# Hybrid attention and SSD block followed by a convolutional feed-forward

A Trainium2 kernel in raw Bass, and a series of changes to it. Each change is traced through the code, then its result is given.

The kernel works on four 128-row token tiles (NT = 4) and runs one program per engine, ordered only by counting semaphores. SP loads weight blocks into two `raw` slots, ACT copies them to a float32r high part in `whi`, DVE subtracts to get the low part in `wlo`, and PE forms three products per block in the eight banks of `ps`. `hi_done`, `lo_done` and `blk_done` hand the two slots on from engine to engine. Attention and SSD groups run in `Fori(0, NG // 2)` loops, two groups per trip, and the merged output, residual and feed-forward phases follow. ACT also takes sums of squares with `accum_out`, Pool turns them into inverse roots, and DVE applies weights and residuals.

## The inputs

The reference program's inputs, by name, type and shape:

~~~text
x: float32 [1, 512, 1024]
positions: int32 [1, 512]
mix_pre_norm: float32 [1, 1024]
w_in: float32 [1, 1024, 8736]
attn_sinks: float32 [1, 16]
ssd_conv_w: float32 [1, 4, 3072]
ssd_conv_b: float32 [1, 3072]
ssd_dt_bias: float32 [1, 32]
ssd_a_log: float32 [1, 32]
ssd_d: float32 [1, 32]
ssd_norm: float32 [1, 2048]
w_attn_out: float32 [1, 1024, 1024]
w_ssd_out: float32 [1, 2048, 1024]
w_out: float32 [1, 1024, 1024]
mix_post_norm: float32 [1, 1024]
ffn_pre_norm: float32 [1, 1024]
w_up: float32 [1, 1024, 5632]
ffn_conv_w: float32 [1, 3, 5632]
ffn_conv_b: float32 [1, 5632]
w_down: float32 [1, 2816, 1024]
ffn_post_norm: float32 [1, 1024]
~~~

## The kernel

This version passes the check below. Parts that the changes do not touch are left out, as marked.

~~~python
from contextlib import ExitStack
import concourse.bass as bass
from concourse import mybir
F32 = mybir.dt.float32
F32R = mybir.dt.float32r
I32 = mybir.dt.int32
ALU = mybir.AluOpType
ACT = mybir.ActivationFunctionType
AX_X = mybir.AxisListType.X
P = 128
EPS = 1e-6
ROPE_THETA = 10000.0
MASKED = -1e30
MAGIC = 1.5 * 2.0 ** 23
TWO_PI = (6.28125, 1.9350051879882812e-03, 3.0199159819567529e-07)
PI = 3.1415925
def hybrid_block(nc, x, positions, mix_pre_norm, w_in, attn_sinks, ssd_conv_w, ssd_conv_b, ssd_dt_bias,
                 ssd_a_log, ssd_d, ssd_norm, w_attn_out, w_ssd_out, w_out, mix_post_norm,
                 ffn_pre_norm, w_up, ffn_conv_w, ffn_conv_b, w_down, ffn_post_norm, out):
    S, D = x.shape[1], x.shape[2]
    NT, KD = S // P, D // P
    NG = 4
    HD, QH = 64, 4
    SH = 8
    QW, KW = QH * HD, HD
    XW = SH * HD
    BLK = 2048
    QKV = QW + 2 * KW + SH
    HALF = HD // 2
    INNER, STATE_W = NG * XW, NG * P
    C_K = NG * QW
    C_V = C_K + NG * KW
    C_Z = C_V + NG * KW
    C_X = C_Z + INNER
    C_B = C_X + INNER
    C_C = C_B + STATE_W
    C_DT = C_C + STATE_W
    C_GA = C_DT + NG * SH
    C_GB = C_GA + D
    FF = w_down.shape[1]
    KF = FF // P
    XT = (INNER + 2 * STATE_W) // P
    KI = INNER // P
    TAPS = ssd_conv_w.shape[1]
    FTAPS = ffn_conv_w.shape[1]
    PER_G = 7
# ... lines 47 to 49 left out
    N_D = N_C2 + 3 * NG
    N_E = N_D + KD // 2
    N_F = N_E + KF
# ... lines 53 to 56 left out
    with ctx:
        def sb(name, shape, dt=F32, where=ctx):
            return where.enter_context(nc.sbuf_tensor(name, shape, dt))
        def sem(name):
            return ctx.enter_context(nc.semaphore(name))
# ... lines 62 to 120 left out
        gctx.close()
        def two(v):
            return v.rearrange("p a b -> p (a b)")
        rhi = sb("rhi", [P, KF, S], F32R)
        rlo = sb("rlo", [P, KF, S], F32R)
        gt = sb("gt", [P, 2, S])
        tga = [gt[:, m, :] for m in range(2)]
        resid = xin
        work = yT[:, 8:16, :]
        squares = [two(oT[:, 4 + 2 * j:6 + 2 * j, :]) for j in range(2)]
        ahead_hi = [two(rhi[:, KF - 8 + 4 * q:KF - 4 + 4 * q, :]) for q in range(2)]
        ahead_lo = [two(rlo[:, KF - 8 + 4 * q:KF - 4 + 4 * q, :]) for q in range(2)]
        normw = oT[:, 0:4, :].rearrange("p a b -> p (a b)").rearrange("p (w d) -> p w d", w=2)
        ps = ctx.enter_context(nc.psum_tensor("ps", [P, 8, 512], F32))
        S_ = {}
        for name in (
            "x_in0", "x_in1", "x_in2", "x_in3", "consts_in", "par_in", "par2_in", "posT_ok", "pool_c", "loaded0", "loaded1", "hi_done", "lo_done", "blk_done",
            "act_chain", "dve_chain", "pool_chain", "xsq", "rstd", "xn", "xT_mm", "u_plain", "uhi_ok", "u_ok", "u2_ok", "yv_zero", "parT_mm", "par_ok",
            "ang_ok", "rope_tab", "params_ok", "hp_ok",
            "qkv_mm", "qkv_sb", "roped", "va_ok", "dtabs", "dtexp", "dt_ok", "decay_mm", "decay_ok",
            "qkT_mm", "qkT_sb", "conv_mm", "tapped", "conv_ok", "tanhed", "silu_ok", "tok_mm", "tok_sb",
            "seg_hi_ok", "seg_lo_ok", "seg_mm", "lexp", "cb_mm", "cbm_ok", "s_mm", "smx", "sexp", "p_ok", "z_mm", "ztanh", "zg_ok",
            "m_ok", "pT_mm", "pT_sb", "y_mm", "y_done", "xdt_ok", "xdtd_ok", "xd_ok", "st_mm", "st_ok", "w_ok", "wsq",
            "yrstd", "yn_ok", "yT_mm", "yT_sb", "o_mm", "o_sb",
# ... lines 145 to 153 left out
        def bank(b, n=512):
            return ps[:, b, 0:n]
        def plain(t):
            return two(work[:, 2 * t:2 * t + 2, :]).rearrange("p (k c) -> p k c", k=KD)
        def tile_done(eng, G, f):
            if f % 2 == 0:
                eng.wait_ge(s["conv_mm"], G * 3 + (f // 2 + 1))
            else:
                eng.wait_ge(s["blk_done"], G * PER_G + (3 + f // 2))
        TOK_BANK = (0, 1, 1, 7, 6)
        def loaded_by(i, q, per=PER_G):
            return 64 * (i * per + q // 2 + 1)
        @block.sync
        def _(sp):
            def put(n, pieces):
                if n >= 2:
                    sp.wait_ge(s["lo_done"], n - 1)
                for dst, src in pieces:
                    sp.dma_start(dst, src).then_inc(loaded[n % 2], 64 // len(pieces))
            def rows_of(w, k0, nk, c0, width):
                return w[k0 * P:(k0 + nk) * P, c0:c0 + width].rearrange("(k p) n -> p k n", p=P)
            for t in range(2):
                sp.dma_start(xin[:, t, :], x2[t * P:(t + 1) * P, :]).then_inc(x_in[t], 16)
            for k in range(TAPS):
                sp.dma_start(prow[k * XT:(k + 1) * XT, 0, :], ssd_conv_w[0, k].rearrange("(t c) -> t c", c=P)).then_inc(s["par_in"], 16)
            at = TAPS * XT
            for v in (ssd_conv_b[0], mix_pre_norm[0]):
                n = v.shape[0] // P
                sp.dma_start(prow[at:at + n, 0, :], v.rearrange("(t c) -> t c", c=P)).then_inc(s["par_in"], 16)
                at += n
            sp.dma_start(posi[:, :], positions[0].rearrange("(t c) -> t c", c=P)).then_inc(s["par_in"], 16)
            for t in range(2, NT):
                sp.dma_start(xin[:, t, :], x2[t * P:(t + 1) * P, :]).then_inc(x_in[t], 16)
            def late_parameters():
                rows = ffn_conv_w[0].rearrange("k (t c) -> (k t) c", c=P)
                sp.dma_start(prow[:, 2, :], rows[0:P]).then_inc(s["par2_in"], 16)
                at = 0
                for v in (ssd_norm[0], ffn_pre_norm[0], ffn_conv_b[0]):
                    n = v.shape[0] // P
                    sp.dma_start(prow[at:at + n, 1, :], v.rearrange("(t c) -> t c", c=P)).then_inc(s["par2_in"], 16)
                    at += n
                sp.dma_start(prow[at:at + FTAPS * 2 * KF - P, 1, :], rows[P:]).then_inc(s["par2_in"], 16)
# ... lines 196 to 218 left out
            def wide(sl):
                return raw[sl].rearrange("p (k n) -> p k n", k=KD)
# ... lines 221 to 228 left out
            for b in range(KD // 2):
                put(N_D + b, [(raw[b % 2].rearrange("p (k n) -> p k n", k=2), rows_of(w_o, 2 * b, 2, 0, D))])
                if b == 0:
                    sp.wait_ge(s["split_lo"], KD + KI)
                    sp.dma_start(resid, x2.rearrange("(t p) d -> p t d", p=P)).then_inc(s["res_in"], 16)
                if b == KD // 2 - 1:
                    sp.wait_ge(s["mg_lo"], KD - 2)
# ... lines 236 to 241 left out
            for t in range(NT - 1):
                sp.wait_ge(s["e_ok"], t + 1)
                sp.dma_start(out2[t * P:(t + 1) * P, :], two(work[:, 2 * t:2 * t + 2, :])).then_inc(s["stored"], 16)
            for h in range(2):
                sp.wait_ge(s["e_ok"], NT + h)
# ... lines 247 to 249 left out
        def _(pool):
            chain = [0]
            def link(ins):
                chain[0] += 1
                ins.then_inc(s["pool_chain"], 1)
                pool.wait_ge(s["pool_chain"], chain[0])
            for t_, v in ((ident, 0.0), (tri, 1.0), (above_f, 1.0)):
                link(pool.memset(t_[:, :], v))
# ... lines 258 to 268 left out
            def inverse_root(dst, ssum, scale, done):
                pool.tensor_scalar(dst, ssum, scale, EPS, ALU.mult, ALU.add).then_inc(s["pool_c"], 1)
                count[0] += 1
                pool.wait_ge(s["pool_c"], count[0])
                pool.tensor_tensor(dst, dst, small[:, 0:1], ALU.pow).then_inc(s[done], 1)
            count = [HALF + 3]
            def root_x(t):
                pool.wait_ge(s["xsq"], t + 1)
                inverse_root(small[:, 8 + t:9 + t], small[:, 4 + t:5 + t], 1.0 / D, "rstd")
            root_x(0)
            root_x(1)
            w0, w1 = tanh_c[:, 0, :], tanh_c[:, 1, :]
            NA = NT * HALF
            r3 = lambda a: a.rearrange("p (t k) -> p t k", t=NT)
            pool.wait_ge(s["posT_ok"], 1)
            link(pool.tensor_tensor(r3(w0[:, 0:NA]), small[:, 12:16].unsqueeze(2).to_broadcast([P, NT, HALF]),
                                    inv[:, :].unsqueeze(1).to_broadcast([P, NT, HALF]), ALU.mult))
            link(pool.tensor_scalar(w1[:, 0:NA], w0[:, 0:NA], 1.0 / 6.283185307179586, MAGIC, ALU.mult, ALU.add))
            link(pool.tensor_scalar(w1[:, 0:NA], w1[:, 0:NA], -MAGIC, None, ALU.add))
            root_x(2)
            for c in TWO_PI:
                link(pool.tensor_scalar(w1[:, NA:2 * NA], w1[:, 0:NA], -c, None, ALU.mult))
                link(pool.tensor_tensor(w0[:, 0:NA], w0[:, 0:NA], w1[:, NA:2 * NA], ALU.add))
                if c == TWO_PI[0]:
                    root_x(3)
            link(pool.tensor_scalar(w0[:, 0:NA], w0[:, 0:NA], PI, -PI, ALU.min, ALU.max))
            link(pool.tensor_scalar(w1[:, 0:NA], w0[:, 0:NA], 0.0, None, ALU.min))
            link(pool.tensor_scalar(w1[:, NA:2 * NA], w0[:, 0:NA], 0.0, None, ALU.max))
            link(pool.tensor_tensor(w1[:, NA:2 * NA], w1[:, NA:2 * NA], w1[:, 0:NA], ALU.subtract))
            pool.tensor_scalar(w0[:, NA:2 * NA], w1[:, NA:2 * NA], -1.0, 1.5707963267948966, ALU.mult, ALU.add).then_inc(s["ang_ok"], 1)
            for t in range(NT):
                pool.wait_ge(s["uhi_ok"], t + 1)
                c = slice(t * P, (t + 1) * P)
                pool.tensor_tensor(ulo[:, KD // 2:, c], plain(t)[:, KD // 2:, :], uhi[:, KD // 2:, c].bitcast(F32),
                                   ALU.subtract).then_inc(s["u2_ok"], 1)
            base = count[0]
            def group(i, p):
                G = i * 2 + p
                def build(t):
                    for q in range(2):
                        a = adt_lo[:, t * SH + 4 * q:t * SH + 4 * q + 4].bitcast(F32)
                        pool.tensor_tensor(seg_lo[:, q, :].rearrange("p (h l) -> p h l", h=4),
                                           tri[:, :].unsqueeze(1).to_broadcast([P, 4, P]),
                                           a.unsqueeze(2).to_broadcast([P, 4, P]), ALU.mult).then_inc(s["seg_lo_ok"], 1)
                pool.wait_ge(s["dt_ok"], G + 1)
                pool.wait_ge(s["seg_mm"], G * 2 * NT)
                build(0)
                view = lambda b: b[:, :].rearrange("p (h d) -> p h d", h=SH)
                bc = lambda a: a.unsqueeze(2).to_broadcast([P, SH, HD])
                for t in range(NT):
                    T = G * NT + t
                    if t < NT - 1:
                        pool.wait_ge(s["seg_mm"], T * 2 + 2)
                        build(t + 1)
                    if t == 0:
# ... lines 324 to 330 left out
                    pool.tensor_tensor(view(xd), x_tok[:, t, :].rearrange("p (h d) -> p h d", h=SH), bc(hpg[:, 2, :]),
                                       ALU.mult).then_inc(s["xd_ok"], 1)
                    pool.wait_ge(s["pool_c"], HALF + 3)
                    pool.wait_ge(s["wsq"], T + 1)
# ... lines 335 to 337 left out
                    pool.wait_ge(s["yn_ok"], T)
                    pool.tensor_tensor(small[:, 17:18], small[:, 20:21], small[:, 0:1], ALU.pow).then_inc(s["yrstd"], 1)
            with pool.Fori(0, NG // 2) as i:
                group(i, 0)
                group(i, 1)
            count[0] = base + NG * NT
            for k in range(KD - 2):
                pool.wait_ge(s["mg_hi"], k + 1)
                pool.tensor_tensor(ulo[:, k, :], oT[:, k, :], uhi[:, k, :].bitcast(F32), ALU.subtract).then_inc(s["mg_lo"], 1)
            for name, t in (("d", 0), ("d", 1), ("h", 0), ("h", 1), ("d", 2), ("h", 2), ("d", 3), ("h", 3)):
                if name == "d":
                    pool.wait_ge(s["d_sq"], t + 1)
                    inverse_root(small[:, 28 + t:29 + t], small[:, 24 + t:25 + t], 1.0 / D, "d_rstd")
                else:
                    pool.wait_ge(s["h_sq"], t + 1)
                    inverse_root(small[:, 36 + t:37 + t], small[:, 32 + t:33 + t], 1.0 / D, "h_rstd")
            for t in range(NT - 1):
                pool.wait_ge(s["e_sq"], t + 1)
                inverse_root(small[:, 48 + t:49 + t], small[:, 40 + t:41 + t], 1.0 / D, "e_rstd")
            c = 48 + NT - 1
            pool.wait_ge(s["e_sq"], NT)
            link(pool.tensor_scalar(small[:, c:c + 1], small[:, 39 + NT:40 + NT], 1.0 / D, EPS, ALU.mult, ALU.add))
            pool.wait_ge(s["e_sq"], NT + 1)
            link(pool.tensor_scalar(small[:, c:c + 1], small[:, 40 + NT:41 + NT], 1.0 / D, small[:, c:c + 1], ALU.mult, ALU.add))
            pool.tensor_tensor(small[:, c:c + 1], small[:, c:c + 1], small[:, 0:1], ALU.pow).then_inc(s["e_rstd"], 1)
        @block.scalar
        def _(act):
            def hi(sl, landed, n_next, width=BLK, into=None):
                act.wait_ge(loaded[sl], landed)
                if n_next is not None:
                    act.wait_ge(s["blk_done"], n_next)
                act.activation(whi[sl][:, 0:width] if into is None else into, raw[sl][:, 0:width], ACT.Copy).then_inc(s["hi_done"], 1)
            def square_x(t):
                act.wait_ge(x_in[t], 16)
                act.activation(junk[:, t * D:(t + 1) * D], xin[:, t, :], ACT.Square,
                               accum_out=small[:, 4 + t:5 + t]).then_inc(s["xsq"], 1)
            def u_hi(t):
                act.wait_ge(s["par_ok"], 2)
                act.wait_ge(s["u_plain"], t + 1)
                act.activation(uhi[:, :, t * P:(t + 1) * P], plain(t), ACT.Copy).then_inc(s["uhi_ok"], 1)
            square_x(0)
            square_x(1)
            act.wait_ge(s["parT_mm"], 2)
            NCP = (TAPS + 1) * XT
            act.activation(par[:, 0, NCP:P], ps[:, 7, NCP:P], ACT.Copy).then_inc(s["par_ok"], 1)
            act.activation(par[:, 0, 0:NCP], ps[:, 7, 0:NCP], ACT.Copy, scale=0.5).then_inc(s["par_ok"], 1)
            act.activation(small[:, 12:16], ps[:, 7, P:P + NT], ACT.Copy).then_inc(s["posT_ok"], 1)
            square_x(2)
            u_hi(0)
            square_x(3)
            hi(0, 64, None, 4 * QKV)
            u_hi(1)
            act.wait_ge(s["parT_mm"], 4)
            act.activation(par[:, 1, 0:KI], ps[:, 3, 0:KI], ACT.Copy, scale=0.5).then_inc(s["par_ok"], 1)
            act.activation(par[:, 1, KI:NR1], ps[:, 3, KI:NR1], ACT.Copy).then_inc(s["par_ok"], 1)
            act.activation(fcw[:, :, :].rearrange("p k t -> p (k t)")[:, 0:P], ps[:, 3, NR1:NR1 + P], ACT.Copy).then_inc(s["par_ok"], 1)
# ... lines 394 to 401 left out
            def group(i, p):
                G = i * 2 + p
                def hi_next(j, width=BLK):
                    q = PER_G * p + j + 1
                    hi(q % 2, loaded_by(i, q), G * PER_G + j, width)
                def tap(f):
                    tile_done(act, G, f)
                    act.activation(conv[:, f, :], bank(4 + f % 4), ACT.Identity, scale=cwg[:, TAPS - 1, f:f + 1],
                                   bias=cwg[:, TAPS, f:f + 1]).then_inc(s["tapped"], 1)
                def tanh(f):
                    act.wait_ge(s["conv_ok"], G * 6 + (f + 1))
                    act.activation(tanh_c[:, f % 2, :], conv[:, f, :], ACT.Tanh).then_inc(s["tanhed"], 1)
                def turn_y(t, first_tile, b):
                    act.activation(yT[:, bass.ds(first_tile, 4), t * P:(t + 1) * P],
                                   bank(b).rearrange("p (f c) -> p f c", f=4), ACT.Copy).then_inc(s["yT_sb"], 1)
                def tok(f):
                    act.wait_ge(s["tok_mm"], G * 5 + (f + 1))
                    if f == 0:
                        act.activation(b_tok[:, :], bank(0), ACT.Copy).then_inc(s["tok_sb"], 1)
                    else:
                        act.activation(x_tok[:, :, (f - 1) * P:f * P], bank(TOK_BANK[f]).rearrange("p (t c) -> p t c", t=NT),
                                       ACT.Copy).then_inc(s["tok_sb"], 1)
                def build(t):
                    for h in range(SH):
                        act.activation(seg_hi[:, h // 4, (h % 4) * P:(h % 4 + 1) * P], tri[:, :], ACT.Copy,
                                       scale=adt_hi[:, t * SH + h:t * SH + h + 1].bitcast(F32)).then_inc(s["seg_hi_ok"], 1)
# ... lines 428 to 454 left out
                act.wait_ge(s["dt_ok"], G + 1)
                act.wait_ge(s["seg_mm"], G * 2 * NT)
                build(0)
                tanh(2)
# ... lines 459 to 471 left out
                tanh(5)
                act.wait_ge(s["xd_ok"], G * NT)
                tok(1)
                for t in range(NT):
                    T = G * NT + t
                    for q in range(2):
                        act.wait_ge(s["seg_mm"], T * 2 + (q + 1))
                        act.wait_ge(s["y_mm"], T)
                        act.activation(decay_m[:, 4 * q:4 * q + 4, :].rearrange("p h l -> p (h l)"), bank(2 + q),
                                       ACT.Exp).then_inc(s["lexp"], 1)
                    def softmax_exp():
                        act.wait_ge(s["smx"], T + 1)
                        pr = probs[:, :, :].rearrange("p h l -> p (h l)")
                        act.activation(pr, pr, ACT.Exp).then_inc(s["sexp"], 1)
                    if t == 0:
                        tok(2)
                        tok(3)
                        tok(4)
                    softmax_exp()
                    if t == NT - 1:
                        hi_next(6, BLK if p else 4 * QKV)
                    if t < NT - 1:
                        act.wait_ge(s["seg_mm"], T * 2 + 2)
                        build(t + 1)
                    if t < NT - 1:
                        act.wait_ge(s["z_mm"], G * (NT - 1) + (t + 1))
                    else:
                        act.wait_ge(s["blk_done"], G * PER_G + PER_G)
                    act.wait_ge(s["zg_ok"], T)
                    act.wait_ge(s["wsq"], T)
# ... lines 502 to 510 left out
                    act.wait_ge(s["w_ok"], T + 1)
                    act.activation(tanh_z[:, :], yv[:, :], ACT.Square, accum_out=small[:, 16:17]).then_inc(s["wsq"], 1)
                hi_next(7, BLK if p else 4 * QKV)
            with act.Fori(0, NG // 2) as i:
# ... lines 515 to 517 left out
            for k in range(KD):
                act.activation(rhi[:, KD + k, :], oT[:, k, :], ACT.Copy).then_inc(s["split_hi"], 1)
            act.wait_ge(s["yT_mm"], NG * NT + 1)
            act.activation(yT[:, KI - 4:KI, (NT - 1) * P:S], bank(7).rearrange("p (f c) -> p f c", f=4), ACT.Copy).then_inc(s["yT_sb"], 1)
            SN = 0
            for k in range(KD):
                act.activation(rhi[:, k, :], yT[:, k, :], ACT.Copy, scale=par[:, 1, SN + k:SN + k + 1]).then_inc(s["split_hi"], 1)
            def gate_a(i, first=False):
                n = i * 2 + N_C1
                if not first:
                    hi(1, 64 * (i + (N_C1 // 2 + 1)), n)
                for m in range(2):
                    if m == 0:
                        act.wait_ge(s["ga_mm"], i + 1)
                    else:
                        act.wait_ge(s["blk_done"], n + 1)
                    act.wait_ge(s["at_ok"], i * 2)
                    act.activation(tga[m], bank(m), ACT.Tanh, scale=0.5).then_inc(s["ga_tanh"], 1)
# ... lines 536 to 539 left out
            act.wait_ge(s["at_ok"], 2 * NG)
            act.wait_ge(s["blk_done"], N_C2)
            for k in range(KD, KI):
                act.activation(rhi[:, k, :], yT[:, k, :], ACT.Copy, scale=par[:, 1, SN + k:SN + k + 1]).then_inc(s["split_hi"], 1)
            with act.Fori(0, NG // 2) as i:
                for q in range(6):
# ... lines 546 to 548 left out
                    if j == 0:
                        for m in range(2):
                            if m == 0:
                                act.wait_ge(s["gb_mm"], i * 2 + (r + 1))
                            else:
                                act.wait_ge(s["blk_done"], n + 1)
                            act.wait_ge(s["so_ok"], i * 4 + 2 * r)
                            act.activation(tga[m], bank(4 + m), ACT.Tanh, scale=0.5).then_inc(s["gb_tanh"], 1)
            act.wait_ge(s["blk_done"], N_D - 2)
            for k in range(KD):
                act.wait_ge(s["so_ok"], k + 1)
                act.activation(uhi[:, k, :], oT[:, k, :], ACT.Copy).then_inc(s["mg_hi"], 1)
            def hi_of(n):
                hi(n % 2, 64 * (n // 2 + 1), n - 1)
            def h_hi(t):
                act.wait_ge(s["h_plain"], t + 1)
                act.activation(uhi[:, :, t * P:(t + 1) * P], plain(t), ACT.Copy).then_inc(s["h_hi"], 1)
            def out_square(t):
                if t < NT - 1:
                    act.wait_ge(s["out_mm"], t + 1)
                else:
                    act.wait_ge(s["blk_done"], N_E)
                if t:
                    act.wait_ge(s["d_sq"], t)
                act.activation(squares[0], two(ps[:, 2 * t:2 * t + 2, :]), ACT.Square,
                               accum_out=small[:, 24 + t:25 + t]).then_inc(s["d_sq"], 1)
            def h_square(t):
                act.wait_ge(s["d_h"], t + 1)
                if t:
                    act.wait_ge(s["h_sq"], t)
                act.activation(squares[1], resid[:, t, :], ACT.Square,
                               accum_out=small[:, 32 + t:33 + t]).then_inc(s["h_sq"], 1)
            def h_norm(t):
                act.wait_ge(s["h_rstd"], t + 1)
                act.activation(two(work[:, 2 * t:2 * t + 2, :]), resid[:, t, :], ACT.Copy,
                               scale=small[:, 36 + t:37 + t]).then_inc(s["hn_ok"], 1)
            for b in range(1, KD // 2):
                hi_of(N_D + b)
# ... lines 587 to 590 left out
            h_square(0)
            h_norm(0)
            h_square(1)
            out_square(2)
            h_norm(1)
            h_hi(0)
            h_square(2)
            h_hi(1)
            out_square(3)
            h_norm(2)
            h_square(3)
            h_norm(3)
            h_hi(2)
            h_hi(3)
            for q in range(2):
                hi(q, 64 * (N_E // 2 + 2), N_E - 1 + q)
            def up(i, first=False):
                for q in range(2):
                    n = i * 2 + (N_E + q)
                    J = i * 2 + q
                    act.wait_ge(s["fpar_ok"], J * 2 + 2)
                    act.wait_ge(s["f_ok"], J)
                    for v in range(2):
                        if v == 0:
                            act.wait_ge(s["up_mm"], J + 1)
                        else:
                            act.wait_ge(s["blk_done"], n + 1)
                        act.activation(work[:, v, :], bank(2 * q + v), ACT.Identity, scale=fpar[:, q, FTAPS - 1, v:v + 1],
                                       bias=fpar[:, q, FTAPS, v:v + 1]).then_inc(s["ftap"], 1)
# ... lines 620 to 626 left out
            with act.Fori(1, KF // 2) as i:
                up(i)
            for b in range(2, KF // 2):
                hi_of(N_F + b)
            for t in range(NT - 1):
                act.wait_ge(s["dn_mm"], t + 1)
                if t:
                    act.wait_ge(s["e_sq"], t)
                act.activation(squares[0], two(ps[:, 2 * t:2 * t + 2, :]), ACT.Square,
                               accum_out=small[:, 40 + t:41 + t]).then_inc(s["e_sq"], 1)
            for h in range(2):
                if h == 0:
                    act.wait_ge(s["dn_mm"], NT)
                else:
                    act.wait_ge(s["blk_done"], N_F + KF // 2)
                act.activation(squares[1][:, 512 * h:512 * h + 512], bank(2 * NT - 2 + h), ACT.Square,
                               accum_out=small[:, 39 + NT + h:40 + NT + h]).then_inc(s["e_sq"], 1)
        @block.vector
        def _(dve):
            links = {"n": 0, "base": 0}
            def link(ins):
                links["n"] += 1
                ins.then_inc(s["dve_chain"], 1)
                dve.wait_ge(s["dve_chain"], links["base"] + links["n"])
            def lo(sl, done, width=BLK, h=None, into=None):
                dve.wait_ge(s["hi_done"], done)
                h = whi[sl][:, 0:width] if h is None else h
                dve.tensor_tensor(wlo[sl][:, 0:width] if into is None else into, raw[sl][:, 0:width], h.bitcast(F32),
                                  ALU.subtract).then_inc(s["lo_done"], 1)
            def heads(a, n, w):
                return a.unsqueeze(2).to_broadcast([P, n, w])
            dve.wait_ge(s["pool_c"], HALF + 3)
            link(dve.tensor_copy(above[:, :], above_f[:, :]))
            link(dve.memset(yv[:, :], 0.0))
            dve.wait_ge(s["par_in"], 16 * 7)
            link(dve.tensor_copy(rtmp[0:NT, 0:P], posi[:, :]))
            def weigh(t, turned, weight, done):
                dve.wait_ge(s[turned], t + 1)
                dve.tensor_tensor(plain(t), two(ps[:, 2 * t:2 * t + 2, :]).rearrange("p (k c) -> p k c", k=KD),
                                  weight.unsqueeze(2).to_broadcast([P, KD, P]), ALU.mult).then_inc(s[done], 1)
            def rest(t, hi_name, done, n=KD):
                dve.wait_ge(s[hi_name], t + 1)
                c = slice(t * P, (t + 1) * P)
                dve.tensor_tensor(ulo[:, 0:n, c], plain(t)[:, 0:n, :], uhi[:, 0:n, c].bitcast(F32), ALU.subtract).then_inc(s[done], 1)
            for t in range(NT + 2):
                if t < NT:
                    dve.wait_ge(s["rstd"], t + 1)
                    dve.tensor_scalar(xin[:, t, :], xin[:, t, :], small[:, 8 + t:9 + t], None, ALU.mult).then_inc(s["xn"], 1)
                if t == NT - 1:
                    lo(0, 1, 4 * QKV)
                if 1 <= t <= NT:
                    dve.wait_ge(s["par_ok"], 1)
                    weigh(t - 1, "xT_mm", par[:, 0, (TAPS + 1) * XT:(TAPS + 1) * XT + KD], "u_plain")
                if t >= 2:
                    rest(t - 2, "uhi_ok", "u_ok", KD // 2)
            lo(1, 2, 4 * QKV)
            dve.wait_ge(s["par_ok"], 5)
            fl = fcw[:, :, :].rearrange("p k t -> p (k t)")
            nb = KI + KD
            link(dve.tensor_copy(fl[:, P:FTAPS * 2 * KF], par[:, 1, nb + 2 * KF:nb + FTAPS * 2 * KF - P + 2 * KF]))
            link(dve.tensor_copy(fl[:, FTAPS * 2 * KF:], par[:, 1, nb:nb + 2 * KF]))
# ... lines 688 to 693 left out
            def group(i, p):
                G = i * 2 + p
                Q0 = PER_G * p
                def lo_next(j, width=BLK):
                    lo((Q0 + j + 1) % 2, G * PER_G + (j + 2), width)
# ... lines 699 to 708 left out
                def silu(f):
                    dve.wait_ge(s["tanhed"], G * 6 + (f + 1))
                    dve.scalar_tensor_tensor(out=conv[:, f, :], in0=tanh_c[:, f % 2, :], scalar=1.0, in1=conv[:, f, :],
                                             op0=ALU.add, op1=ALU.mult).then_inc(s["silu_ok"], 1)
                dve.wait_ge(s["xd_ok"], G * NT)
                cw = par[:, 0, 0:(TAPS + 1) * XT].rearrange("p (k t) -> p k t", k=TAPS + 1)
                dve.tensor_copy(cwg[:, :, 2:6], cw[:, :, bass.ds(G * 4, 4)]).then_inc(s["params_ok"], 1)
# ... lines 716 to 776 left out
                def norm_y(T):
                    dve.wait_ge(s["yrstd"], T + 1)
                    dve.tensor_scalar(yv[:, :], yv[:, :], small[:, 17:18], 0.5, ALU.mult, ALU.mult).then_inc(s["yn_ok"], 1)
                for t in range(NT):
                    T = G * NT + t
                    dve.wait_ge(s["cb_mm"], T + 1)
                    dve.tensor_tensor(cb_m[:, :], bank(6, P), tri[:, :], ALU.mult).then_inc(s["cbm_ok"], 1)
                    def mask_decays(quads):
                        for q in quads:
                            dve.wait_ge(s["lexp"], T * 2 + (q + 1))
                            if q == 0:
                                dve.wait_ge(s["cbm_ok"], T + 1)
                            m = decay_m[:, 4 * q:4 * q + 4, :]
                            dve.tensor_tensor(m, m, cb_m[:, :].unsqueeze(1).to_broadcast([P, 4, P]), ALU.mult).then_inc(s["m_ok"], 1)
                    def times_dt():
                        dve.wait_ge(s["y_mm"], T)
                        if t == 0:
                            dve.wait_ge(s["tok_sb"], G * 5 + 5)
                        dve.tensor_tensor(h8(xdt[:, :]), h8(x_tok[:, t, :]), heads(dt_s[:, t, :], SH, HD), ALU.mult).then_inc(s["xdt_ok"], 1)
# ... lines 796 to 857 left out
            def split_y(k, count):
                dve.wait_ge(s["split_hi"], count)
                dve.scalar_tensor_tensor(out=rlo[:, k, :], in0=yT[:, k, :], scalar=par[:, 1, k:k + 1],
                                         in1=rhi[:, k, :].bitcast(F32), op0=ALU.mult, op1=ALU.subtract).then_inc(s["split_lo"], 1)
            for k in range(KD):
                split_y(k, KD + k + 1)
            def gate_a(i, first=False):
# ... lines 865 to 868 left out
                for m in range(2):
# ... lines 870 to 872 left out
                    else:
                        dve.wait_ge(s["blk_done"], n + 2)
                    dve.scalar_tensor_tensor(out=oT[:, bass.ds(i * 2 + m, 1), :], in0=gt[:, m:m + 1, :], scalar=1.0,
                                             in1=ps[:, 2 + m:3 + m, :], op0=ALU.add, op1=ALU.mult).then_inc(s["at_ok"], 1)
# ... lines 877 to 882 left out
            with dve.Fori(0, NG // 2) as i:
                links["n"], links["base"] = 0, i * 4 + before
                for q in range(6):
# ... lines 886 to 888 left out
                    if j == 2:
                        for m in range(2):
# ... lines 891 to 893 left out
                            else:
                                dve.wait_ge(s["blk_done"], n + 1)
                            link(dve.scalar_tensor_tensor(out=tga[m], in0=tga[m], scalar=1.0, in1=bank(6 + m),
                                                          op0=ALU.add, op1=ALU.mult))
# ... lines 898 to 900 left out
            for k in range(KD - 2, KD):
                dve.wait_ge(s["mg_hi"], k + 1)
                dve.tensor_tensor(ulo[:, k, :], oT[:, k, :], uhi[:, k, :].bitcast(F32), ALU.subtract).then_inc(s["mg_lo2"], 1)
            for b in range(1, KD // 2):
                lo((N_D + b) % 2, N_D + b + 1)
            lo(0, N_E + 1, h=ahead_hi[0], into=ahead_lo[0])
            dve.wait_ge(s["res_in"], 48)
            def out_weighted(t):
                dve.wait_ge(s["d_sq"], t + 1)
                link(dve.tensor_tensor(two(work[:, 2 * t:2 * t + 2, :]), two(ps[:, 2 * t:2 * t + 2, :]), normw[:, 0, :], ALU.mult))
            def residual(t):
                dve.wait_ge(s["d_rstd"], t + 1)
                dve.scalar_tensor_tensor(out=resid[:, t, :], in0=two(work[:, 2 * t:2 * t + 2, :]), scalar=small[:, 28 + t:29 + t],
                                         in1=resid[:, t, :], op0=ALU.mult, op1=ALU.add).then_inc(s["d_h"], 1)
            def weigh_h(t):
                weigh(t, "hT_mm", par[:, 1, KI:KI + KD], "h_plain")
            def rest_h(t):
                rest(t, "h_hi", "h_ok")
# ... lines 919 to 937 left out
            UP_LINKS = 2 * 4
            def up(i, first=False):
                links["n"], links["base"] = 0, i * UP_LINKS + before
                for q in range(2):
                    J = i * 2 + q
                    n = J + N_E
                    for v in range(2):
                        dve.tensor_copy(fpar[:, q, :, v:v + 1], fcw[:, :, bass.ds(J + KF * v, 1)]).then_inc(s["fpar_ok"], 1)
                    for v in range(2):
                        dve.wait_ge(s["ftap"], J * 2 + (v + 1))
# ... lines 948 to 968 left out
                up(i)
            links["n"], links["base"] = before + UP_LINKS * (KF // 2), 0
            for b in range(2, KF // 2):
                lo((N_F + b) % 2, N_F + b + 1)
            for t in range(NT - 1):
                wt = two(work[:, 2 * t:2 * t + 2, :])
                dve.wait_ge(s["e_sq"], t + 1)
                link(dve.tensor_tensor(wt, two(ps[:, 2 * t:2 * t + 2, :]), normw[:, 1, :], ALU.mult))
                dve.wait_ge(s["e_rstd"], t + 1)
                dve.scalar_tensor_tensor(out=wt, in0=wt, scalar=small[:, 48 + t:49 + t], in1=resid[:, t, :],
                                         op0=ALU.mult, op1=ALU.add).then_inc(s["e_ok"], 1)
            t = NT - 1
            for h in range(2):
                dve.wait_ge(s["e_sq"], NT + h)
                link(dve.tensor_tensor(work[:, 2 * t + h, :], bank(2 * t + h), normw[:, 1, 512 * h:512 * h + 512], ALU.mult))
            dve.wait_ge(s["e_rstd"], NT)
            for h in range(2):
                dve.scalar_tensor_tensor(out=work[:, 2 * t + h, :], in0=work[:, 2 * t + h, :], scalar=small[:, 48 + t:49 + t],
                                         in1=resid[:, t, 512 * h:512 * h + 512], op0=ALU.mult, op1=ALU.add).then_inc(s["e_ok"], 1)
        @block.tensor
        def _(pe):
            def tiles(w, k):
                return w.rearrange("p (k n) -> p k n", k=k)
            def features(b, sl, m, acts, first=True, last=True, span=slice(0, S), split=None):
                hi_, lo_ = (tiles(w, KD) for w in split or (whi[sl][:, :], wlo[sl][:, :]))
                for k in range(KD):
                    ah, al = acts(k)
                    c = slice(m * P, (m + 1) * P)
                    pe.matmul(bank(b)[:, span], hi_[:, k, c], ah[:, span], start=first and k == 0, stop=False)
                    pe.matmul(bank(b)[:, span], hi_[:, k, c], al[:, span], start=False, stop=False)
                    ins = pe.matmul(bank(b)[:, span], lo_[:, k, c], ah[:, span], start=False, stop=last and k == KD - 1)
                return ins
            def tokens(o, ah, al, wh, wl, first, last):
                pe.matmul(o, ah, wh, start=first, stop=False)
                pe.matmul(o, al, wh, start=False, stop=False)
                return pe.matmul(o, ah, wl, start=False, stop=last)
            def u(k):
                return uhi[:, k, :], ulo[:, k, :]
            def turn_tile(t, src, done):
                for k in range(KD):
                    ins = pe.transpose(ps[:, 2 * t + k // 4, (k % 4) * P:(k % 4 + 1) * P], src[:, k * P:(k + 1) * P], ident[:, :])
                ins.then_inc(s[done], 1)
            pe.wait_ge(s["pool_c"], HALF + 1)
            pe.wait_ge(s["par_in"], 16 * 7)
            pe.transpose(ps[:, 7, 0:P], prow[:, 0, :], ident[:, :]).then_inc(s["parT_mm"], 1)
            pe.wait_ge(s["dve_chain"], 3)
            pe.transpose(ps[:, 7, P:P + NT], rtmp[0:NT, 0:P], ident[0:NT, 0:NT]).then_inc(s["parT_mm"], 1)
            for t in range(NT):
                pe.wait_ge(s["xn"], t + 1)
                if t == NT - 1:
                    pe.wait_ge(s["par_ok"], 2)
                    pe.wait_ge(s["posT_ok"], 1)
                turn_tile(t, xin[:, t, :], "xT_mm")
            pe.wait_ge(s["par2_in"], 16 * 5)
            pe.wait_ge(s["u_plain"], 2)
            pe.transpose(ps[:, 3, 0:NR1], prow[0:NR1, 1, :], ident[0:NR1, 0:NR1]).then_inc(s["parT_mm"], 1)
            pe.transpose(ps[:, 3, NR1:NR1 + P], prow[:, 2, :], ident[:, :]).then_inc(s["parT_mm"], 1)
            def turn_y(b):
                for f in range(4):
                    ins = pe.transpose(ps[:, b, f * P:(f + 1) * P], yv[:, f * P:(f + 1) * P], ident[:, :])
                ins.then_inc(s["yT_mm"], 1)
            def group(i, p):
                G = i * 2 + p
                Q0 = PER_G * p
                def block_ready(j):
                    pe.wait_ge(s["lo_done"], G * PER_G + (j + 1))
                    return (Q0 + j) % 2
# ... lines 1036 to 1083 left out
                def tok(f):
                    pe.wait_ge(s["silu_ok"], G * 6 + (1 if f == 0 else f + 2))
                    if f < 2:
                        pe.wait_ge(s["qkT_sb"], G * 3 + (f + 1))
                    elif f == 2:
                        pe.wait_ge(s["tok_sb"], G * 5 + 2)
                    elif f == 3:
                        pe.wait_ge(s["conv_ok"], G * 6 + 4)
                    else:
                        pe.wait_ge(s["cbm_ok"], G * NT + 1)
                    for t in range(NT):
                        ins = pe.transpose(ps[:, TOK_BANK[f], t * P:(t + 1) * P], conv[:, f + (f > 0), t * P:(t + 1) * P], ident[:, :])
                    ins.then_inc(s["tok_mm"], 1)
                tok(0)
                tok(1)
                for t in range(NT):
                    T = G * NT + t
# ... lines 1101 to 1132 left out
                    def turn_p():
                        pe.wait_ge(s["p_ok"], T + 1)
                        for h in range(QH):
                            ins = pe.transpose(ps[:, 4, h * P:(h + 1) * P], probs[:, h, 0:P], ident[:, :])
                        ins.then_inc(s["pT_mm"], 1)
# ... lines 1138 to 1215 left out
                def o(k):
                    if first:
                        pe.wait_ge(s["split_lo"], k + 1)
                    return rhi[:, KD + k, :], rlo[:, KD + k, :]
# ... lines 1220 to 1256 left out
                def ready(b):
                    pe.wait_ge(s["lo_done"], n0 + b + 1)
                    tile_ok(2 * b + 2)
# ... lines 1260 to 1282 left out
            def bank_ok(b):
                if b >= 6:
                    pe.wait_ge(s["so_ok"], KD)
            order = range(NT)
            def turn_h(t):
                pe.wait_ge(s["hn_ok"], t + 1)
                turn_tile(t, two(work[:, 2 * t:2 * t + 2, :]), "hT_mm")
            def between(t, b):
                if (t, b) == (NT - 2, KD // 2 - 1):
                    turn_h(0)
                if (t, b) == (NT - 1, KD // 2 - 1):
                    turn_h(1)
            def merged_ok(k):
                pe.wait_ge(s["mg_lo"] if k <= KD - 2 else s["mg_lo2"], k if k <= KD - 2 else k - (KD - 2))
# ... lines 1297 to 1309 left out
            def up(i):
                for q in range(2):
                    J = i * 2 + q
                    pe.wait_ge(s["lo_done"], J + (N_E + 1))
                    pe.wait_ge(s["f_ok"], J - 1)
                    features(2 * q, q, 0, u).then_inc(s["up_mm"], 1)
                    features(2 * q + 1, q, 1, u).then_inc(s["blk_done"], 1)
# ... lines 1317 to 1319 left out
            def bank_ok(b):
                if b < 4:
                    pe.wait_ge(s["f_ok"], KF - 1 + b // 2)
            all_tokens(KF // 2, N_F, rhi, rlo, lambda k: pe.wait_ge(s["flo_ok"], k), bank_ok, "dn_mm")
def bass_f32_inverse(k, width):
    import numpy as np
    return np.float32(1.0) / np.float32(ROPE_THETA ** (2.0 * k / width))
PAIR_LINKS = 150
_INS = ['x', 'positions', 'mix_pre_norm', 'w_in', 'attn_sinks', 'ssd_conv_w', 'ssd_conv_b', 'ssd_dt_bias',
        'ssd_a_log', 'ssd_d', 'ssd_norm', 'w_attn_out', 'w_ssd_out', 'w_out', 'mix_post_norm',
        'ffn_pre_norm', 'w_up', 'ffn_conv_w', 'ffn_conv_b', 'w_down', 'ffn_post_norm']
def kernel(**inputs):
# ... lines 1332 to 1337 left out
    for name in _INS:
        a = _np.ascontiguousarray(inputs[name])
        arrays[f"in_{name}_dram"] = a
        args.append(nc.dram_tensor(f"in_{name}_dram", a.shape, _mybir.dt.from_np(a.dtype), kind="ExternalInput").ap())
    shape = tuple(inputs["x"].shape)
    args.append(nc.dram_tensor("out_0_dram", shape, _mybir.dt.float32, kind="ExternalOutput").ap())
# ... lines 1344 to 1347 left out
~~~

## The check

Each version is built for the chip and then run in the instruction-level simulator with its race detector on. The run must end, and the outputs must be finite and agree with the reference within bounds. A version can fail by a data race (a PSUM bank conflict among them), a semaphore race, a deadlock, NaN or inf, wrong values, a read of memory that it has not written, or a refusal by the build. The simulator fills memory that was never written with NaN and refuses most reads of bytes that still belong to an earlier tile.

## Change 1, to the kernel above

~~~diff
--- before.py
+++ after.py
@@ -490,7 +490,7 @@
                     softmax_exp()
                     if t == NT - 1:
                         hi_next(6, BLK if p else 4 * QKV)
-                    if t < NT - 1:
+                    elif t:
                         act.wait_ge(s["seg_mm"], T * 2 + 2)
                         build(t + 1)
                     if t < NT - 1:
@@ -594,9 +594,9 @@
             out_square(2)
             h_norm(1)
             h_hi(0)
-            h_square(2)
             h_hi(1)
             out_square(3)
+            h_square(2)
             h_norm(2)
             h_square(3)
             h_norm(3)
@@ -658,7 +658,7 @@
             dve.wait_ge(s["pool_c"], HALF + 3)
             link(dve.tensor_copy(above[:, :], above_f[:, :]))
             link(dve.memset(yv[:, :], 0.0))
-            dve.wait_ge(s["par_in"], 16 * 7)
+            dve.wait_ge(s["par_in"], 16 * 2)
             link(dve.tensor_copy(rtmp[0:NT, 0:P], posi[:, :]))
             def weigh(t, turned, weight, done):
                 dve.wait_ge(s[turned], t + 1)
~~~

The change limits ACT's `build(t + 1)` to middle tiles, moves `h_square(2)` behind `out_square(3)`, and lowers DVE's `par_in` wait before copying `posi` from 16 * 7 to 16 * 2. Two things are to be checked: whether every tile's `seg_hi` is still built and counted in `seg_hi_ok`, and whether the shortened `par_in` wait guarantees that `posi` has landed before `rtmp` is written.

ACT calls `build(0)` before the tile loop, and each `build` raises `seg_hi_ok` SH = 8 times. In the loop `if t == NT - 1:` takes t = 3, and `elif t:` takes t = 1 and 2, which build tiles 2 and 3. The old branch also took t = 0 and built tile 1. That tile is now missing, so a group raises `seg_hi_ok` by 24 for four tiles instead of 32. This is a fault, but it lies inside `group`, which runs after the prologue.

SP issues seven DMAs on `par_in`, 16 each and with no wait between them: four rows of `ssd_conv_w`, then `ssd_conv_b`, `mix_pre_norm` and, seventh, `posi`. The Trainium skill, "DMA: Bandwidth & Descriptors", states that completion is not FIFO per issuing engine and that DMAs in flight on one semaphore fill each other's counts. A value of 32 out of 112 may therefore come from any two of the seven. DVE passes `dve.wait_ge(s["par_in"], 16 * 2)` in the prologue and can copy `posi` into `rtmp` before the positions have landed.

Verdict: it fails with a semaphore race.

Result: the version failed with a semaphore race.

~~~text
SemaphoreRace: DVE (I-1797) waits for semaphore $105 par_in >= 32, which can be met by SP (I-54) (incremented it to 16), SP (I-55) (incremented it to 32) and also by SP (I-59) (incremented it to 96), SP (I-60) (incremented it to 112): on hardware the wait may pass after either.
~~~

## Change 2, to the kernel above

~~~diff
--- before.py
+++ after.py
@@ -135,7 +135,7 @@
         S_ = {}
         for name in (
             "x_in0", "x_in1", "x_in2", "x_in3", "consts_in", "par_in", "par2_in", "posT_ok", "pool_c", "loaded0", "loaded1", "hi_done", "lo_done", "blk_done",
-            "act_chain", "dve_chain", "pool_chain", "xsq", "rstd", "xn", "xT_mm", "u_plain", "uhi_ok", "u_ok", "u2_ok", "yv_zero", "parT_mm", "par_ok",
+            "dve_chain", "pool_chain", "xsq", "rstd", "xn", "xT_mm", "u_plain", "uhi_ok", "u_ok", "u2_ok", "parT_mm", "par_ok",
             "ang_ok", "rope_tab", "params_ok", "hp_ok",
             "qkv_mm", "qkv_sb", "roped", "va_ok", "dtabs", "dtexp", "dt_ok", "decay_mm", "decay_ok",
             "qkT_mm", "qkT_sb", "conv_mm", "tapped", "conv_ok", "tanhed", "silu_ok", "tok_mm", "tok_sb",
@@ -275,8 +275,8 @@
             def root_x(t):
                 pool.wait_ge(s["xsq"], t + 1)
                 inverse_root(small[:, 8 + t:9 + t], small[:, 4 + t:5 + t], 1.0 / D, "rstd")
-            root_x(0)
-            root_x(1)
+            for t in range(NT):
+                root_x(t)
             w0, w1 = tanh_c[:, 0, :], tanh_c[:, 1, :]
             NA = NT * HALF
             r3 = lambda a: a.rearrange("p (t k) -> p t k", t=NT)
@@ -285,12 +285,9 @@
                                     inv[:, :].unsqueeze(1).to_broadcast([P, NT, HALF]), ALU.mult))
             link(pool.tensor_scalar(w1[:, 0:NA], w0[:, 0:NA], 1.0 / 6.283185307179586, MAGIC, ALU.mult, ALU.add))
             link(pool.tensor_scalar(w1[:, 0:NA], w1[:, 0:NA], -MAGIC, None, ALU.add))
-            root_x(2)
             for c in TWO_PI:
                 link(pool.tensor_scalar(w1[:, NA:2 * NA], w1[:, 0:NA], -c, None, ALU.mult))
                 link(pool.tensor_tensor(w0[:, 0:NA], w0[:, 0:NA], w1[:, NA:2 * NA], ALU.add))
-                if c == TWO_PI[0]:
-                    root_x(3)
             link(pool.tensor_scalar(w0[:, 0:NA], w0[:, 0:NA], PI, -PI, ALU.min, ALU.max))
             link(pool.tensor_scalar(w1[:, 0:NA], w0[:, 0:NA], 0.0, None, ALU.min))
             link(pool.tensor_scalar(w1[:, NA:2 * NA], w0[:, 0:NA], 0.0, None, ALU.max))
@@ -344,7 +341,7 @@
             for k in range(KD - 2):
                 pool.wait_ge(s["mg_hi"], k + 1)
                 pool.tensor_tensor(ulo[:, k, :], oT[:, k, :], uhi[:, k, :].bitcast(F32), ALU.subtract).then_inc(s["mg_lo"], 1)
-            for name, t in (("d", 0), ("d", 1), ("h", 0), ("h", 1), ("d", 2), ("h", 2), ("d", 3), ("h", 3)):
+            for name, t in (("d", 0), ("d", 1), ("h", 0), ("h", 1), ("d", 2), ("d", 3), ("h", 2), ("h", 3)):
                 if name == "d":
                     pool.wait_ge(s["d_sq"], t + 1)
                     inverse_root(small[:, 28 + t:29 + t], small[:, 24 + t:25 + t], 1.0 / D, "d_rstd")
@@ -484,13 +481,18 @@
                         pr = probs[:, :, :].rearrange("p h l -> p (h l)")
                         act.activation(pr, pr, ACT.Exp).then_inc(s["sexp"], 1)
                     if t == 0:
+                        hi_next(5)
+                        act.wait_ge(s["xd_ok"], G * NT)
+                        tok(1)
                         tok(2)
                         tok(3)
                         tok(4)
+                        act.wait_ge(s["seg_mm"], T * 2 + 2)
+                        build(1)
                     softmax_exp()
                     if t == NT - 1:
                         hi_next(6, BLK if p else 4 * QKV)
-                    if t < NT - 1:
+                    elif t:
                         act.wait_ge(s["seg_mm"], T * 2 + 2)
                         build(t + 1)
                     if t < NT - 1:
@@ -594,9 +596,9 @@
             out_square(2)
             h_norm(1)
             h_hi(0)
-            h_square(2)
             h_hi(1)
             out_square(3)
+            h_square(2)
             h_norm(2)
             h_square(3)
             h_norm(3)
@@ -668,17 +670,27 @@
                 dve.wait_ge(s[hi_name], t + 1)
                 c = slice(t * P, (t + 1) * P)
                 dve.tensor_tensor(ulo[:, 0:n, c], plain(t)[:, 0:n, :], uhi[:, 0:n, c].bitcast(F32), ALU.subtract).then_inc(s[done], 1)
-            for t in range(NT + 2):
-                if t < NT:
-                    dve.wait_ge(s["rstd"], t + 1)
-                    dve.tensor_scalar(xin[:, t, :], xin[:, t, :], small[:, 8 + t:9 + t], None, ALU.mult).then_inc(s["xn"], 1)
-                if t == NT - 1:
-                    lo(0, 1, 4 * QKV)
-                if 1 <= t <= NT:
-                    dve.wait_ge(s["par_ok"], 1)
-                    weigh(t - 1, "xT_mm", par[:, 0, (TAPS + 1) * XT:(TAPS + 1) * XT + KD], "u_plain")
-                if t >= 2:
-                    rest(t - 2, "uhi_ok", "u_ok", KD // 2)
+            def scale_x(t):
+                dve.wait_ge(s["rstd"], t + 1)
+                dve.tensor_scalar(xin[:, t, :], xin[:, t, :], small[:, 8 + t:9 + t], None, ALU.mult).then_inc(s["xn"], 1)
+            def weigh_x(t):
+                dve.wait_ge(s["par_ok"], 1)
+                weigh(t, "xT_mm", par[:, 0, (TAPS + 1) * XT:(TAPS + 1) * XT + KD], "u_plain")
+            def rest_x(t):
+                rest(t, "uhi_ok", "u_ok", KD // 2)
+            scale_x(0)
+            scale_x(1)
+            weigh_x(0)
+            scale_x(2)
+            scale_x(3)
+            weigh_x(1)
+            rest_x(0)
+            lo(0, 1, 4 * QKV)
+            weigh_x(2)
+            rest_x(1)
+            weigh_x(3)
+            rest_x(2)
+            rest_x(3)
             lo(1, 2, 4 * QKV)
             dve.wait_ge(s["par_ok"], 5)
             fl = fcw[:, :, :].rearrange("p k t -> p (k t)")
~~~

The change drops two semaphore names, reorders the `root_x`, `scale_x`, `weigh_x`, `rest_x` and square steps, and adds `hi_next(5)`, `tok(1)` and `build(1)` calls at tile 0. Two things are to be checked: whether each group still raises `tok_sb` and `hi_done` by the counts its waiters assume, and whether the reordered prologue leaves no circular wait among `xsq`, `rstd`, `u_plain` and `uhi_ok`.

`hi_next(j)` copies block `q = PER_G * p + j + 1` from `raw[q % 2]` to `whi[q % 2]` and raises `hi_done` once. DVE's `lo_next(j)` waits for `hi_done` at `G * PER_G + (j + 2)`, so a group owns seven raises, one per block, and block 6 already has its own. The diff adds `hi_next(5)` and removes no call: eight raises, and block 6 is copied twice. At p = 0 both copies write `whi[0]`, and both wait for `loaded[0]` at `64 * (i * 7 + 4)` and `blk_done` at `G * 7 + 5`. The first copy has already met these counts, so they hold nothing back and do not show that its write is finished. The repeated `tok(1)` likewise gives six `tok_sb` raises against `G * 5`, but it stands behind `hi_next(5)`.

In the prologue `square_x(3)` follows `u_hi(0)`, which needs `u_plain` >= 1. `weigh_x(0)` raises that ahead of `scale_x(3)`, the step that needs `rstd` >= 4 and so `xsq` >= 4. That order closes no circle.

The two writes to `whi[0]` are unordered, and the second can read a `raw[0]` that SP is refilling.

Verdict: it fails with a data race.

Result: the version failed with a data race.

~~~text
RaceCondition: Single-core race (core 0)
WRITE(whi0) without proper synchronization with prior op WRITE(whi0) which is Activation instruction #61, but this WRITE is only synchronized with Activation instructions through #59.
Prior Instruction I-879 : ACT Activation wait:S[blk_done]>=R[Activation_tmp_857] out=[dt.float32r@whi0_set:[[2048, 128], [1, 2048]]] in=[dt.float32@raw0_set:[[2048, 128], [1, 2048]], 0, 1, 0] func=ActivationFunctionType.Copy  update:S[hi_done]++1
Current Instruction I-907 : ACT Activation wait:S[blk_done]>=R[Activation_tmp_857] out=[dt.float32r@whi0_set:[[2048, 128], [1, 2048]]] in=[dt.float32@raw0_set:[[2048, 128], [1, 2048]], 0, 1, 0] func=ActivationFunctionType.Copy  update:S[hi_done]++1
~~~

## Change 3, to the kernel above

~~~diff
--- before.py
+++ after.py
@@ -594,9 +594,9 @@
             out_square(2)
             h_norm(1)
             h_hi(0)
-            h_square(2)
             h_hi(1)
             out_square(3)
+            h_square(2)
             h_norm(2)
             h_square(3)
             h_norm(3)
@@ -668,17 +668,27 @@
                 dve.wait_ge(s[hi_name], t + 1)
                 c = slice(t * P, (t + 1) * P)
                 dve.tensor_tensor(ulo[:, 0:n, c], plain(t)[:, 0:n, :], uhi[:, 0:n, c].bitcast(F32), ALU.subtract).then_inc(s[done], 1)
-            for t in range(NT + 2):
-                if t < NT:
-                    dve.wait_ge(s["rstd"], t + 1)
-                    dve.tensor_scalar(xin[:, t, :], xin[:, t, :], small[:, 8 + t:9 + t], None, ALU.mult).then_inc(s["xn"], 1)
-                if t == NT - 1:
-                    lo(0, 1, 4 * QKV)
-                if 1 <= t <= NT:
-                    dve.wait_ge(s["par_ok"], 1)
-                    weigh(t - 1, "xT_mm", par[:, 0, (TAPS + 1) * XT:(TAPS + 1) * XT + KD], "u_plain")
-                if t >= 2:
-                    rest(t - 2, "uhi_ok", "u_ok", KD // 2)
+            def scale_x(t):
+                dve.wait_ge(s["rstd"], t + 1)
+                dve.tensor_scalar(xin[:, t, :], xin[:, t, :], small[:, 8 + t:9 + t], None, ALU.mult).then_inc(s["xn"], 1)
+            def weigh_x(t):
+                dve.wait_ge(s["par_ok"], 1)
+                weigh(t, "xT_mm", par[:, 0, (TAPS + 1) * XT:(TAPS + 1) * XT + KD], "u_plain")
+            def rest_x(t):
+                rest(t, "uhi_ok", "u_ok", KD // 2)
+            scale_x(0)
+            scale_x(1)
+            weigh_x(0)
+            scale_x(2)
+            scale_x(3)
+            weigh_x(1)
+            rest_x(0)
+            lo(0, 1, 4 * QKV)
+            weigh_x(2)
+            rest_x(1)
+            weigh_x(3)
+            rest_x(2)
+            rest_x(3)
             lo(1, 2, 4 * QKV)
             dve.wait_ge(s["par_ok"], 5)
             fl = fcw[:, :, :].rearrange("p k t -> p (k t)")
~~~

The change moves `h_square(2)` behind `out_square(3)` on ACT and unrolls DVE's opening loop into `scale_x`, `weigh_x` and `rest_x` calls in a new order. Two things are to be checked: whether the opening order leaves no circular wait among `rstd`, `xsq`, `u_plain` and `uhi_ok`, and whether Pool's unchanged order of `d_sq` and `h_sq` waits can be met by ACT's new order.

On DVE only `scale_x(3)` moves, to a place ahead of `weigh_x(1)` and `rest_x(0)`. It needs `rstd` >= 4, hence Pool's `root_x(3)` and `xsq` >= 4 from `square_x(3)`. ACT issues `square_x(3)` after `u_hi(0)`, which needs `u_plain` >= 1. `weigh_x(0)` raises that count ahead of `scale_x(3)`, and its own `xT_mm` >= 1 needs, of these tile steps, only `scale_x(0)`. `u_hi(1)`, which needs `weigh_x(1)`, comes after `square_x(3)`. Every wait points to an earlier step, and each count still rises in tile order.

Pool waits for `d_sq` 3, `h_sq` 3, then `d_sq` 4. ACT now raises `d_sq` 4 before `h_sq` 3, and a `wait_ge` accepts a count reached early. `h_square(2)` needs `d_h` >= 3, so `residual(2)` and `d_rstd` 3, which Pool produces before it waits for `h_sq` 3. The later Pool results serve `h_norm(2)`, `h_norm(3)` and, through `residual(3)`, `h_square(3)`; all remain behind `h_hi(1)` and `out_square(3)`. `residual(3)` needs `d_sq` 4 through `d_rstd`, so in the kernel that passes nothing that `h_hi(1)` or `out_square(3)` awaits can lie behind it on DVE. `h_square(2)` keeps its wait on `h_sq` >= 2 before it rewrites `squares[1]`.

Verdict: it passes the check.

Result: the version passed the check.
